# A change to a kernel

A Trainium2 kernel in raw Bass for eight cores. Each change is traced through the code before it is run; then its result is given, and at the end why.

## The inputs

From the reference program:

~~~python
D_MODEL = 2048
BATCH = 1
SEQ = 256
DEPTH = 1
NSA_HEADS = 16
NSA_KV_HEADS = 4
NSA_Q_PER_KV = NSA_HEADS // NSA_KV_HEADS
NSA_HEAD_DIM = 128
CMP_BLOCK = 32
CMP_STRIDE = 16
SLC_BLOCK = 64
SLC_TOP = 16
WINDOW = 512
Q_BLOCK = 128
ROPE_THETA = 500000.0
ROPE_DIM = NSA_HEAD_DIM // 4
SSM_D_INNER = D_MODEL
SSM_HEAD_DIM = 64
SSM_HEADS = SSM_D_INNER // SSM_HEAD_DIM
SSM_GROUPS = 4
SSM_HEADS_PER_GROUP = SSM_HEADS // SSM_GROUPS
SSM_STATE = 128
SSM_CONV = 4
SSM_CHUNK = 128
SSM_CONV_CH = SSM_D_INNER + 2 * SSM_GROUPS * SSM_STATE
PEER_HEADS = 8
PEER_N_KEYS = 128
PEER_N_EXPERTS = PEER_N_KEYS * PEER_N_KEYS
PEER_D_KEY = 256
PEER_TOPK = 16
TOKEN_BLOCK = 128
Q_COLS = NSA_HEADS * NSA_HEAD_DIM
KV_COLS = 3 * 2 * NSA_KV_HEADS * NSA_HEAD_DIM
NSA_GATE_COLS = 3 * NSA_HEADS
Z_COLS = SSM_D_INNER
XBC_COLS = SSM_CONV_CH
DT_COLS = SSM_HEADS
MERGE_COLS = 2 * D_MODEL
IN_SIZES = (Q_COLS, KV_COLS, NSA_GATE_COLS, Z_COLS, XBC_COLS, DT_COLS, MERGE_COLS)
EPS = 1e-6
~~~

The reference program's inputs, by name, type and shape, before any split over the cores:

~~~text
x: float32 [1, 256, 2048]
attn_norm: float32 [1, 2048]
w_in: float32 [1, 2048, 14416]
gate_bias: float32 [1, 2, 2048]
nsa_cmp_pos: float32 [1, 2, 32, 128]
nsa_cmp_w1: float32 [1, 2, 4096, 128]
nsa_cmp_b1: float32 [1, 2, 128]
nsa_cmp_w2: float32 [1, 2, 128, 128]
ssm_conv_w: float32 [1, 4, 3072]
ssm_conv_b: float32 [1, 3072]
ssm_dt_bias: float32 [1, 32]
ssm_a_log: float32 [1, 32]
ssm_d: float32 [1, 32]
ssm_norm: float32 [1, 2048]
w_branch_nsa: float32 [1, 2048, 2048]
w_branch_ssm: float32 [1, 2048, 2048]
w_out: float32 [1, 2048, 2048]
ffn_norm: float32 [1, 2048]
peer_w_q: float32 [1, 2048, 2048]
peer_sub_keys: float32 [1, 8, 2, 128, 128]
peer_u: float32 [1, 16384, 2048]
peer_v: float32 [1, 16384, 2048]
final_norm: float32 [2048]
~~~

## The kernel

This version passes the check below. Parts that the changes do not touch are left out, as marked.

~~~python
from contextlib import ExitStack
import numpy as np
import concourse.bass as bass
from concourse import mybir
from concourse.alu_op_type import AluOpType as ALU
ACT = mybir.ActivationFunctionType
AX = mybir.AxisListType
F32 = mybir.dt.float32
# ... lines 9 to 14 stand in the diff
KT = D // P
S = 256
ST = S // P
OWN = S // CORES
OWN_AT = S - OWN
J = P // OWN
COLS = D // J
EPS = 1e-6
NEG = -1e30
FLOOR = -3.0e38
HEADS, GROUPS, HD = 16, 4, 128
# ... lines 26 to 28 left out
NC = S // CS - CB // CS + 1
GN = GROUPS * NC
ROPE = HD // 4
THETA = 500000.0
SH, SHG, SPD = 32, 8, 64
CONV = 4
X_T, B_T = 16, 4
PH, NKEY, TOPK = 8, 128, 16
PASSES = PH // J
EXPERTS = PASSES * TOPK
PIECE = 2048
# ... lines 40 to 45 stand in the diff
T_MASK, T_CB, T_C01, T_TRI, T_QCOS, T_QSIN = 0, S, S + NC, S + 2 * NC, S + 2 * NC + ST * OWN, \
    S + 2 * NC + ST * OWN + ROPE // 2
T_END = T_QSIN + ROPE // 2
V_AN, V_CW, V_CBI, V_B1, V_POS, V_DTB, V_AL, V_D, V_W2 = 0, 16, 112, 136, 138, 202, 234, 266, 298
V_END = V_W2 + 2 * P
O_SN, O_FFN, O_FIN = range(3)
def stream_order():
    of = lambda kind, n=KT: [(kind, i) for i in range(n)]
    def spread_over(heavy, light):
# ... lines 55 to 72 left out
BEFORE_IN_BANK = {"mg0": "q", "c": "z", "mg1": "c", "bn": "mg0", "bs": "mg1", "wo": "bn", "wqa": "bs", "wqb": "wo"}
READ_BY = {"q": ("q_raw", 1), "z": ("z_ready", 1), "mg0": ("gate_ready", 1), "c": ("c_kept", 1), "mg1": ("gate_ready", 2),
           "bn": ("bn_gated", 1), "bs": ("bs_gated", 1), "wo": ("x2_ready", 1)}
FIRST_OUT = {"cmpk": 0, "cmpv": 4, "slck": 8, "wink": 12, "v": 16, "b": 20, "x": 24}
K_AT = {"cmpk": 0, "slck": 4, "wink": 8, "cmpv": 12}
def core_tables(core):
# ... lines 79 to 88 left out
    for st in range(ST):
        at = r[:, None] + st * P
        table[:, T_TRI + st * OWN:T_TRI + (st + 1) * OWN] = (at >= pad) & (at <= OWN_AT + np.arange(OWN)[None, :])
# ... lines 92 to 94 left out
    key_table = np.concatenate([np.tile(np.cos(ang), (2, 1)), np.concatenate([-np.sin(ang), np.sin(ang)])], axis=1)
# ... lines 96 to 99 left out
class Steps:
    def __init__(self, eng, sem):
        self.eng, self.sem, self.n = eng, sem, 0
    def mark(self, ins):
        self.n += 1
        ins.then_inc(self.sem, 1)
    def wait(self):
        self.eng.wait_ge(self.sem, self.n)
    def __call__(self, ins):
        self.mark(ins)
        self.wait()
    def apart(self, ins):
        self(ins)
        self.eng.nop(nofuse=True)
def build(nc, a):
    with ExitStack() as ctx:
        def sb(name, n, dt=F32, stack=ctx):
            return stack.enter_context(nc.sbuf_tensor(name + "_sb", [P, n], dt))
        def sem(name):
            return ctx.enter_context(nc.semaphore(name))
# ... lines 120 to 129 stand in the diff
        mT = sb("mT", ST * SH * OWN)
        vtok = sb("vtok", ST * 2 * 512)
        bT = kT[:, 0:B_T * S]
        conv_buf = sb("conv_buf", 2 * S)
        xs_buf = sb("xs_buf", 2 * S)
        c_T = sb("c_T", GROUPS * OWN)
        q_row, z_row, g0_row, g1_row, sq_row = (sb(n, COLS) for n in ("q_row", "z_row", "g0_row", "g1_row", "sq_row"))
        c_pre = q_row[:, 0:S]
        qT = sb("qT", 512)
        oT = qT
        late_rows = late[:, 0:4 * COLS]
        x2_row, h2_row, fT = (late[:, n * COLS:(n + 1) * COLS] for n in (4, 5, 6))
        kc, vc = sb("kc", GN), sb("vc", GROUPS * HD)
        dtT = conv_buf[:, 0:S]
        hid_row, hid = xs_buf[:, 0:P], xs_buf[:, P:P + 2 * GN]
        const, table, par = sb("const", C_END), sb("table", T_END), sb("par", V_END)
        dt_s = sb("dt_s", 64 * 9)
# ... lines 147 to 153 stand in the diff
        bank = [ctx.enter_context(nc.psum_tensor(f"bank{i}", [P, 512], F32)) for i in range(8)]
        ident, ones, tri, same = (const[:, c:c + P] for c in (C_IDENT, C_ONES, C_TRI, C_SAME))
        iota16 = const[:, C_IOTA:C_IOTA + 16]
        own_eye = ident[:, P - OWN:P]
        own_tri = table[:, T_TRI:T_TRI + ST * OWN]
        def own_par(k):
            return late_rows[:, k * COLS:(k + 1) * COLS]
        def slot_ap(n, width=PIECE):
            at = (n % SLOTS) * PIECE
            return ring[:, at:at + width]
        bias_rows = {"mg0": g0_row[0:J, :], "mg1": g1_row[0:J, :]}
        norm_rows = late[0:J, 4 * COLS:7 * COLS]
        own_sums = tok[:, 0:SH * OWN]
        placed = [tok[:, 2048:2048 + CB * GN], vtok[:, 0:CB * GN]]
        probs = [tok[:, b * 512:(b + 1) * 512] for b in range(2)]
        probs_T = [tok[:, 1024 + b * 512:1024 + (b + 1) * 512] for b in range(2)]
        cmp_probs, cmp_probs_T = tok[:, 2048:2048 + GN], tok[:, 2112:2112 + GROUPS * P]
        def sq_sum(c):
            return mT[:, (4 + c) * S:(5 + c) * S]
        def rot_tmp(n):
            return tok[0:ROPE, (n % 2) * 512:(n % 2 + 1) * 512]
# ... lines 175 to 183 stand in the diff
        v_step, a_step = sem("v_step"), sem("a_step")
        x_in = [sem(f"x_in{c}") for c in range(4)]
        E = {}
        def ev(name):
            if name not in E:
                E[name] = sem(name)
            return E[name]
        block = ctx.enter_context(nc.Block())
        def out_of(kind, i):
            return FIRST_OUT[kind] + i
        def lo_ap(n):
            at = (n % SLOTS) * PIECE
            return ring_lo[:, at:at + PIECE]
        def hi_of(m):
            return w_hi[:, (m % 2) * PIECE:(m % 2 + 1) * PIECE]
        def wait_used(eng, kind, i):
            eng.wait_ge(piece_used, AT[kind, i] + 1)
        def wait_product(eng, kind):
# ... lines 202 to 211 stand in the diff
            return (n - N_STREAM) // SLOTS + 1
        @block.sync
        def _(sp):
            for c in range(4):
                sp.dma_start(tok[:, c * 1024:(c + 1) * 1024], a["x_T"][:, c * 1024:(c + 1) * 1024]).then_inc(x_in[c], 16)
            for n, (kind, i) in enumerate(STREAM):
                if n >= SLOTS:
                    sp.wait_ge(piece_used, n - SLOTS + 1)
                width = KT * SMALL if kind == "small" else PIECE
                sp.dma_start(slot_ap(n, width), a[kind][i]).then_inc(landed[n % SLOTS], 16)
# ... lines 222 to 225 left out
        def _(pe):
            def use_piece(n):
                pe.wait_ge(landed[n % SLOTS], 16 * (n // SLOTS + 1))
# ... lines 229 to 233 left out
            def feature_tile(n, kind, i):
# ... lines 235 to 238 left out
                for part, (w, x) in enumerate(((hi, h_hi), (hi, h_lo), (lo, h_hi))):
                    if m == 0 and part == 1:
                        pe.wait_ge(ev("h_lo"), 4)
                    if part == 2:
                        pe.wait_ge(lo_ready, m + 1)
                    for k in range(KT):
                        if m == 0 and part == 0 and k % 4 == 0:
                            pe.wait_ge(ev("h_hi"), k // 4 + 1)
                        mm = pe.matmul(bank[o % 2][:, 0:S], w[:, k * P:(k + 1) * P], x[:, k * S:(k + 1) * S],
                                       start=(part == 0 and k == 0), stop=(part == 2 and k == KT - 1))
                mm.then_inc(piece_used, 1)
            def value_piece(n, i):
# ... lines 251 to 253 left out
                for part, (w, x) in enumerate(((hi, h_hi), (hi, h_lo), (lo, h_hi))):
                    if part == 2:
                        pe.wait_ge(lo_ready, m + 1)
                    for st in range(ST):
                        if quarter == 0 and part == 0:
                            wait_bank_read(out_of("v", 2 * b) + st)
                        for k in range(4):
                            kt = quarter * 4 + k
                            mm = pe.matmul(bank[st][:, :], x[:, kt * S + st * P:kt * S + (st + 1) * P],
                                           w[:, k * 512:(k + 1) * 512], start=(quarter == 0 and part == 0 and k == 0),
                                           stop=(quarter == 3 and part == 2 and k == 3))
# ... lines 265 to 267 left out
            def wait_own_bank_read(kind):
                if kind in BEFORE_IN_BANK:
                    name, count = READ_BY[BEFORE_IN_BANK[kind]]
                    pe.wait_ge(ev(name), count)
            def own_piece(n, kind, i, lhs, per=1):
                b, w, cols = own_bank(kind), slot_ap(n), COLS // per
# ... lines 274 to 276 left out
                for k in range(per):
                    kt = i * per + k
                    for j in range(J):
                        at = k * J * cols + j * cols
                        mm = pe.matmul(b[j * OWN:(j + 1) * OWN, 0:cols], lhs(kt), w[:, at:at + cols],
                                       start=(kt == 0), stop=(kt == KT - 1 and kind not in bias_rows))
# ... lines 283 to 328 left out
            def w1_piece(n, m):
# ... lines 330 to 333 left out
                for l in range(8):
                    at = m * 8 + l
# ... lines 336 to 339 left out
            def turn_hidden():
                pe.wait_ge(ev("hid_kept"), 2)
                pe.transpose(bank[6][:, 0:P], hid_row[:, :], ident).then_inc(ev("hid_turned"), 1)
# ... lines 343 to 360 left out
            def scores(g):
# ... lines 362 to 364 left out
                for b in range(2):
                    at = (K_AT[("slck", "wink")[b]] + g) * S
# ... lines 367 to 381 left out
            def attend(g):
# ... lines 383 to 385 left out
                for b in range(2):
                    for st in range(ST):
                        at = (b * ST + st) * 512 + g * P
# ... lines 389 to 400 left out
            def decay_sums():
# ... lines 402 to 405 left out
                pe.matmul(bank[4][:, 96:128], tri, dta[:, SH:2 * SH], start=False, stop=True).then_inc(ev("acs_sum"), 1)
# ... lines 407 to 451 left out
            def join_rows(x, out, done):
                pe.matmul(out[:, 0:1], same, x, start=True, stop=True).then_inc(done, 1)
            def turn_own_x(c):
                pe.wait_ge(x_in[c], 16)
                for q in range(KT // J):
                    at = (c * (KT // J) + q) * S
# ... lines 458 to 538 left out
            for i in range(KT):
# ... lines 540 to 543 left out
            for i in range(KT):
# ... lines 545 to 551 left out
            for s, kind in enumerate(("wqa", "wqb")):
                for i in range(8):
                    own_piece(AT[kind, i], kind, i, from_rows(fT), per=2)
                    if (kind, i) == ("wqa", 3):
                        for j in range(J):
                            rows = slice(j * OWN, (j + 1) * OWN)
                            pe.matmul(bank[(0, 1, 6, 7)[j]][:, :], same[rows, :], h2_row[rows, :], start=True, stop=True)\
# ... lines 559 to 566 left out
                for c in range(2):
                    for j in range(J):
                        at = ((s * J + j) * 2 + c) * NKEY
                        mm = pe.matmul(bank[5][j * OWN:(j + 1) * OWN, c * NKEY:(c + 1) * NKEY],
                                       qT[:, c * P + j * OWN:c * P + (j + 1) * OWN], sub_keys[:, at:at + NKEY],
                                       start=True, stop=True)
                mm.then_inc(ev("key_scores"), 1)
            pe.wait_ge(ev("h_rep_kept"), J)
            for j in range(J):
# ... lines 576 to 582 stand in the diff
                by_block = slot_ap(n).rearrange("p (h q j c) -> p h j q c", h=2, q=2, j=J)
# ... lines 584 to 598 stand in the diff
                pe.wait_ge(ev("x3_sq"), h + 1)
                mm = pe.matmul(bank[6][:, 0:1], same, stat[:, 80 + h:81 + h], start=(h == 0), stop=(h == 1))
                if h == 1:
                    mm.then_inc(ev("x3_sum"), 1)
            pe.wait_ge(ev("picked"), EXPERTS)
            for q in range(QUARTERS):
                last_quarter(q)
            join_half(0)
            join_half(1)
        @block.gpsimd
        def _(pool):
            pool.memset(ones, 1.0).then_inc(ev("shapes_made"), 1)
            pool.wait_ge(ev("shapes_made"), 1)
            pool.affine_select(ident, ones, pattern=[[-1, P]], compare_op=ALU.is_equal, fill=0.0, base=0,
                               channel_multiplier=1).then_inc(ev("shapes_made"), 1)
            pool.affine_select(tri, ones, pattern=[[1, P]], compare_op=ALU.is_ge, fill=0.0, base=0,
# ... lines 615 to 621 left out
            for c in range(4):
                pool.wait_ge(ev("h_ready"), c + 1)
                pool.tensor_copy(h_end[:, c * 256:(c + 1) * 256].rearrange("p (k t) -> p k t", k=4),
                                 tok[:, c * 1024:(c + 1) * 1024].rearrange("p (k t) -> p k t", k=4)[:, :, S - 64:S])\
# ... lines 626 to 630 left out
            for m, (kind, e) in enumerate(gathers):
                n = N_STREAM + m
                if kind == "u" and e % TOPK == 0:
                    pool.wait_ge(ev("expert_ready"), e // TOPK + 1)
                if m < SLOTS:
                    pool.wait_ge(piece_used, n - SLOTS + 1)
                else:
                    last_kind, last = gathers[m - SLOTS]
                    pool.wait_ge(ev("u_used" if last_kind == "u" else "v_used"), last + 1)
# ... lines 640 to 649 stand in the diff
                        .then_inc(gathered[n % SLOTS], 16)
        @block.scalar
        def _(act):
            st = Steps(act, a_step)
            act.dma_start(par[:, :], a["par"]).then_inc(ev("par_in"), 16)
            def copy(out, x):
                return act.activation(out, x, ACT.Copy)
            def root(src, count):
                act.wait_ge(ev(src), count)
                act.activation(stat[:, 2:3], stat[:, 1:2], ACT.Sqrt).then_inc(ev(src + "_root"), 1)
            for c in range(4):
                act.wait_ge(x_in[c], 16)
                act.activation(kT[:, c * 1024:(c + 1) * 1024], tok[:, c * 1024:(c + 1) * 1024], ACT.Square)\
# ... lines 663 to 666 left out
            act.activation(mT[:, S:2 * S], mT[:, 0:S], ACT.Sqrt).then_inc(ev("x_root"), 1)
            def split_hi(m):
                n = AT[HEAVY[m]]
                act.wait_ge(landed[n % SLOTS], 16 * (n // SLOTS + 1))
                if m >= 2:
                    wait_used(act, *HEAVY[m - 2])
                copy(hi_of(m), slot_ap(n)).then_inc(hi_ready, 1)
            split_hi(0)
            for c in range(4):
                act.wait_ge(ev("h_ready"), c + 1)
                copy(h_hi[:, c * 1024:(c + 1) * 1024], tok[:, c * 1024:(c + 1) * 1024]).then_inc(ev("h_hi"), 1)
            act.wait_ge(ev("own_x_turned"), 4)
            copy(own_x[:, :], bank[4][:, :]).then_inc(ev("own_x_kept"), 1)
            def keep_dt():
                wait_used(act, "small", 0)
                copy(dtT[:, :], bank[6][:, 0:S]).then_inc(ev("dt_kept"), 1)
                act.activation(gate[:, 0:12], bank[5][:, 0:12], ACT.Sigmoid).then_inc(ev("gates"), 1)
            def keep_tile(kind, i):
# ... lines 685 to 687 left out
                at = (K_AT[kind] + i) * S
                copy(kT[:, at:at + S], bank[out_of(kind, i) % 2][:, 0:S]).then_inc(tile_kept, 1)
            def keep_values(b):
                wait_used(act, "v", 4 * b + 3)
                for t in range(ST):
                    copy(vtok[:, (b * ST + t) * 512:(b * ST + t + 1) * 512], bank[t][:, :]).then_inc(tile_kept, 1)
# ... lines 694 to 704 left out
            def keep_x(i):
                act.wait_ge(ev("x_turned"), i + 1)
                copy(tok[:, :].rearrange("p (s f) -> p s f", s=ST)[:, :, i * P:(i + 1) * P],
                     bank[4 + i % 2][:, 0:S].rearrange("p (s f) -> p s f", s=ST)).then_inc(ev("x_kept"), 1)
            def exp_scores(g):
                act.wait_ge(ev("scored"), g + 1)
                for b in range(2):
                    part = probs[g % 2][:, b * S:(b + 1) * S]
                    act.activation(part, part, ACT.Exp, bias=stat[:, 16 + g * 2 + b:17 + g * 2 + b],
                                   accum_out=stat[:, 32 + g * 2 + b:33 + g * 2 + b]).then_inc(ev("exps"), 1)
            def keep_probs(g):
# ... lines 716 to 718 left out
                copy(probs_T[g % 2], bank[6][:, :]).then_inc(ev("probs_kept"), 1)
# ... lines 720 to 722 left out
            def keep_norms():
                for n in range(3):
                    act.wait_ge(ev("norm_spread"), n + 1)
                    copy(own_par(n), bank[(0, 1, 6)[n]][:, :]).then_inc(ev("norm_kept"), 1)
            for n, (kind, i) in enumerate(STREAM[:AT["bs", 0]]):
# ... lines 728 to 741 left out
                elif (kind, i) == ("q", 15):
                    wait_product(act, "q")
                    copy(q_row[:, :], own_bank("q")[:, :]).then_inc(ev("q_raw"), 1)
# ... lines 745 to 747 left out
                elif (kind, i) == ("c", 3):
                    wait_product(act, "c")
                    copy(c_pre[:, :], own_bank("c")[:, 0:S]).then_inc(ev("c_kept"), 1)
                if (kind, i) == ("slck", 1):
                    act.wait_ge(ev("dt_in"), 1)
                    act.activation(dt_s[:, 192:256], dt_s[:, 128:192], ACT.Exp, scale=-1.0).then_inc(ev("dt_exp"), 1)
                    act.activation(dt_s[:, 256:288], par[:, V_AL:V_AL + SH], ACT.Exp).then_inc(ev("dt_exp"), 1)
                elif (kind, i) == ("wink", 0):
                    wait_used(act, "w1", 3)
                    act.wait_ge(ev("hid_cleared"), 1)
                    for c in range(2):
                        rows = slice(c * 64, c * 64 + GN)
                        copy(hid_row[rows, :], bank[7][rows, 0:P]).then_inc(ev("hid_kept"), 1)
                    for t in range(ST):
                        act.wait_ge(ev("seg_ready"), t + 1)
                        half = mT[:, t * SH * OWN:(t + 1) * SH * OWN]
                        act.activation(half, half, ACT.Exp).then_inc(ev("decay"), 1)
                elif (kind, i) == ("wink", 2):
                    act.wait_ge(ev("hid_turned"), 1)
                    for c in range(2):
                        act.activation(hid[:, c * GN:(c + 1) * GN], bank[6][:, c * 64:c * 64 + GN], ACT.Gelu,
                                       bias=par[:, V_B1 + c:V_B1 + c + 1]).then_inc(ev("hid_ready"), 1)
                elif (kind, i) == ("v", 0):
                    act.wait_ge(ev("kc_done"), 1)
                    copy(kc[:, :], bank[7][:, 0:GN]).then_inc(ev("kc_kept"), 1)
                    act.wait_ge(ev("vc_done"), 1)
                    copy(vc[0:NC, :], bank[6][0:NC, :]).then_inc(ev("vc_kept"), 1)
                elif (kind, i) == ("mg0", 15):
                    gate_of("mg0", g0_row[:, :], 1)
                elif (kind, i) == ("v", 7):
                    act.wait_ge(ev("cmp_scored"), 1)
                    for g in range(GROUPS):
                        part = cmp_probs[:, g * NC:(g + 1) * NC]
                        act.activation(part, part, ACT.Exp, bias=stat[:, 48 + g:49 + g],
                                       accum_out=stat[:, 56 + g:57 + g]).then_inc(ev("cmp_exps"), 1)
                    exp_scores(0)
                elif (kind, i) == ("b", 0):
                    exp_scores(1)
                    act.wait_ge(ev("cmp_turned"), 1)
                    copy(cmp_probs_T[0:NC, :], bank[6][0:NC, :]).then_inc(ev("cmp_probs_kept"), 1)
# ... lines 788 to 797 left out
                elif (kind, i) == ("x", 2):
                    act.wait_ge(ev("attended"), GROUPS)
                    copy(oT[:, :], bank[7][:, :]).then_inc(ev("o_kept"), 1)
# ... lines 801 to 814 left out
            copy(fT, bank[4][:, :]).then_inc(ev("f_kept"), 1)
            act.wait_ge(ev("merged_turned"), 1)
            wait_product(act, "bs")
            copy(fT, bank[5][:, :]).then_inc(ev("f_kept"), 1)
# ... lines 819 to 821 left out
            copy(fT, bank[4][:, :]).then_inc(ev("f_kept"), 1)
            for j in range(J):
                act.wait_ge(ev("h_rep"), j + 1)
                copy(h_rep[:, j * COLS:(j + 1) * COLS], bank[(0, 1, 6, 7)[j]][:, :]).then_inc(ev("h_rep_kept"), 1)
            for s, kind in enumerate(("wqa", "wqb")):
                wait_product(act, kind)
                copy(q_row[:, 0:2 * P], own_bank(kind)[:, 0:2 * P]).then_inc(ev("pq_kept"), 1)
                act.wait_ge(ev("pq_turned"), s + 1)
                if s == 1:
                    act.wait_ge(ev("key_scores"), s)
                copy(qT[:, 0:2 * P], bank[4][:, 0:2 * P]).then_inc(ev("pqT_kept"), 1)
# ... lines 833 to 845 stand in the diff
                act.activation(sq_row[:, h * S:(h + 1) * S], bank[h][:, 0:S], ACT.Square,
                               accum_out=stat[:, 80 + h:81 + h]).then_inc(ev("x3_sq"), 1)
            root("x3_var", 1)
        @block.vector
        def _(v):
            st = Steps(v, v_step)
            def inverse_root(var, root, tmp, out):
                st(v.reciprocal(out, root))
                st(v.tensor_tensor(tmp, out, out, ALU.mult))
                st(v.tensor_tensor(tmp, tmp, var, ALU.mult))
                st(v.tensor_scalar(tmp, tmp, -0.5, 1.5, ALU.mult, ALU.add))
                st(v.tensor_tensor(out, out, tmp, ALU.mult))
            def row_rstd(total, n, name):
                v.tensor_scalar(stat[:, 1:2], total, 1.0 / n, EPS, ALU.mult, ALU.add).then_inc(ev(name), 1)
# ... lines 860 to 864 left out
            st(v.tensor_reduce(same[:, 0:OWN], ident.rearrange("p (j t) -> p t j", j=J), AX.X, ALU.add))
            v.tensor_copy(same[:, OWN:P].rearrange("p (j t) -> p j t", j=J - 1),
                          same[:, 0:OWN].unsqueeze(1).broadcast_to([P, J - 1, OWN])).then_inc(ev("same_made"), 1)
            for c in range(4):
                v.wait_ge(ev("sq_ready"), c + 1)
                v.tensor_reduce(sq_sum(c), kT[:, c * 1024:(c + 1) * 1024].rearrange("p (k t) -> p t k", k=4), AX.X, ALU.add)\
# ... lines 871 to 873 left out
                for k in range(4 * c, 4 * c + 4):
                    st.mark(v.tensor_scalar(tok[:, k * S:(k + 1) * S], tok[:, k * S:(k + 1) * S],
# ... lines 876 to 878 left out
            v.tensor_scalar(mT[:, 0:S], bank[7][:, 0:S], 1.0 / D, EPS, ALU.mult, ALU.add).then_inc(ev("x_var"), 1)
            v.wait_ge(ev("x_var"), 1)
            v.wait_ge(ev("x_root"), 1)
            r1 = mT[:, 3 * S:4 * S]
            inverse_root(mT[:, 0:S], mT[:, S:2 * S], mT[:, 2 * S:3 * S], r1)
            def split_h(c):
                v.wait_ge(ev("h_hi"), c + 1)
                at = slice(c * 1024, (c + 1) * 1024)
                v.tensor_tensor(h_lo[:, at], tok[:, at], h_hi[:, at].bitcast(F32), ALU.subtract).then_inc(ev("h_lo"), 1)
            def split_lo(m):
                n = AT[HEAVY[m]]
                v.wait_ge(hi_ready, m + 1)
                v.tensor_tensor(lo_ap(n), slot_ap(n), hi_of(m).bitcast(F32), ALU.subtract).then_inc(lo_ready, 1)
            for c in range(4):
                x = tok[:, c * 1024:(c + 1) * 1024].rearrange("p (k t) -> p k t", k=4)
                v.tensor_tensor(x, x, r1.unsqueeze(1).broadcast_to([P, 4, S]), ALU.mult).then_inc(ev("h_ready"), 1)
# ... lines 895 to 902 left out
            def dt_bias():
                v.wait_ge(ev("dt_turned"), 1)
                st(v.tensor_tensor(by_tile(dt), by_tile(bank[4][:, 0:64]),
                                   par[:, V_DTB:V_DTB + SH].unsqueeze(1).broadcast_to([P, ST, SH]), ALU.add))
                st(v.tensor_scalar(s_, dt, -1.0, None, ALU.mult))
                v.tensor_tensor(mag, dt, s_, ALU.max).then_inc(ev("dt_in"), 1)
            def softplus():
                v.wait_ge(ev("dt_exp"), 2)
                st(v.tensor_scalar(s_, u, 2.0, None, ALU.add))
# ... lines 912 to 914 left out
                st(v.tensor_scalar(acc, s2, 1.0 / 17, 1.0 / 15, ALU.mult, ALU.add))
# ... lines 916 to 935 left out
            def segments():
                v.wait_ge(ev("own_acs"), 1)
                for t in range(ST):
                    for half in range(2):
                        h0 = half * SH // 2
                        at = t * SH * OWN + half * 512
# ... lines 942 to 953 left out
            def rope_k(n):
                if n == 0:
# ... lines 956 to 958 left out
                    v.wait_ge(ev("h_lo"), 4)
# ... lines 960 to 971 left out
                v.tensor_tensor(k, k, other, ALU.add).then_inc(ev("k_roped"), 1)
            def place(c):
# ... lines 974 to 980 left out
                for r in range(CB // CS):
                    pos = par[:, V_POS + c * CB + r * CS:V_POS + c * CB + (r + 1) * CS]
                    for g in range(GROUPS):
                        ins = v.tensor_tensor(out[:, r * CS:(r + 1) * CS, g, :], chunks[:, :, g, r:r + NC],
                                              pos.unsqueeze(2).broadcast_to([P, CS, NC]), ALU.add)
                ins.then_inc(ev("placed"), 1)
            def rope_q():
# ... lines 988 to 998 left out
                v.tensor_tensor(x2, tmp[:, 2], tmp[:, 3], ALU.add).then_inc(ev("q_roped"), 1)
# ... lines 1000 to 1004 left out
            def cmp_score():
# ... lines 1006 to 1010 left out
                v.tensor_reduce(stat[:, 48:52], c3, AX.X, ALU.max, negate=True).then_inc(ev("cmp_scored"), 1)
# ... lines 1012 to 1021 left out
            def score(g):
# ... lines 1023 to 1029 left out
                v.tensor_reduce(stat[:, 16 + 2 * g:18 + 2 * g], p3, AX.X, ALU.max, negate=True).then_inc(ev("scored"), 1)
            def prob(g):
# ... lines 1032 to 1036 left out
                v.tensor_tensor(p3, p3, w.unsqueeze(2).broadcast_to([P, 2, S]), ALU.mult).then_inc(ev("probs"), 1)
            def conv(tile, n, o):
# ... lines 1039 to 1046 left out
                for back in range(1, CONV):
                    ins = v.scalar_tensor_tensor(out[:, back:S], u[:, 0:S - back], w(CONV - 1 - back), out[:, back:S],
# ... lines 1049 to 1052 left out
            def conv_c():
                v.wait_ge(ev("c_turned"), 1)
                for g in range(GROUPS):
                    tile = X_T + B_T + g
                    out, at = c_T[:, g * OWN:(g + 1) * OWN], (g % 2) * P + (g // 2) * 64 + OWN
# ... lines 1058 to 1065 left out
            def mixing():
# ... lines 1067 to 1076 left out
                for t in range(ST):
                    m = mT[:, t * SH * OWN:(t + 1) * SH * OWN].rearrange("p (g h t) -> p g h t", g=GROUPS, h=SHG)
                    ins = v.tensor_tensor(m, m, cb[:, t * P:(t + 1) * P].rearrange("p (g t) -> p g t", g=GROUPS)
# ... lines 1080 to 1084 left out
                last = mT[:, (ST - 1) * SH * OWN:ST * SH * OWN]
                v.tensor_tensor(last, last, skip, ALU.add).then_inc(ev("m_ready"), 1)
# ... lines 1087 to 1140 left out
            v.tensor_tensor(g0_row[:, :], g0_row[:, :], own_bank("bn")[:, :], ALU.mult).then_inc(ev("bn_gated"), 1)
# ... lines 1142 to 1154 left out
            v.tensor_tensor(g1_row[:, :], g1_row[:, :], g0_row[:, :], ALU.add).then_inc(ev("merged"), 1)
            wait_product(v, "wo")
            v.wait_ge(ev("own_x_kept"), 1)
            v.tensor_tensor(x2_row, own_bank("wo")[:, :], own_x[:, :], ALU.add).then_inc(ev("x2_ready"), 1)
            v.wait_ge(ev("x2_ready"), 1)
            v.tensor_tensor_reduce(out=sq_row[:, :], in0=x2_row, in1=x2_row, scale=1.0, scalar=0.0,
                                   op0=ALU.mult, op1=ALU.add, accum_out=stat[:, 0:1]).then_inc(ev("x2_sq"), 1)
# ... lines 1162 to 1165 left out
            sc, sc2, cand, cand2, eq, eq2 = (top[:, n * 256:(n + 1) * 256] for n in range(6))
            sv, sif = top[:, 1536:1568], top[:, 1568:1600]
            si = top[:, 1600:1632].bitcast(U32)
            best, pos = top[:, 1632:1648], top[:, 1648:1664].bitcast(U32)
            pa, pb = top[:, 1664:1680].bitcast(U32), top[:, 1680:1696].bitcast(U32)
            paf, pbf = top[:, 1696:1712], top[:, 1712:1728]
            key0, key1, total = top[:, 1728:1744], top[:, 1744:1760], top[:, 1760:1761]
            mat = lambda x: x.rearrange("p (k a) -> p k a", k=TOPK)
            rows = lambda x: x.unsqueeze(2).broadcast_to([P, TOPK, TOPK])
            cols = lambda x: x.unsqueeze(1).broadcast_to([P, TOPK, TOPK])
            def choose(s):
# ... lines 1177 to 1182 left out
                for x, y, val, at in halves:
                    st.mark(v.max(val[:, 0:8], x))
                st.wait()
                v.nop(nofuse=True)
                for x, y, val, at in halves:
                    st.mark(v.max_index(at[:, 0:8], val[:, 0:8], x))
                    st.mark(v.match_replace(y, val[:, 0:8], x, FLOOR))
                st.wait()
                v.nop(nofuse=True)
                for x, y, val, at in halves:
                    st.mark(v.max(val[:, 8:16], y))
                st.wait()
                v.nop(nofuse=True)
                for x, y, val, at in halves:
                    st.mark(v.max_index(at[:, 8:16], val[:, 8:16], y))
                st.apart(v.tensor_tensor(mat(cand), rows(sv[:, 0:16]), cols(sv[:, 16:32]), ALU.add))
                st.mark(v.tensor_copy(sif, si))
                st.apart(v.max(best[:, 0:8], cand))
                st.mark(v.max_index(pos[:, 0:8], best[:, 0:8], cand))
# ... lines 1202 to 1204 left out
                st.mark(v.tensor_scalar(pa, pos, 4, None, ALU.logical_shift_right))
                st(v.tensor_scalar(pb, pos, 15, None, ALU.bitwise_and))
                st.mark(v.tensor_copy(paf, pa))
                st(v.tensor_copy(pbf, pb))
                both = ((paf, eq, key0), (pbf, eq2, key1))
                for place_, e, _ in both:
                    st.mark(v.tensor_tensor(mat(e), rows(place_), cols(iota16), ALU.is_equal))
                st.wait()
                for c, (_, e, _) in enumerate(both):
                    st.mark(v.tensor_tensor(mat(e), mat(e), cols(sif[:, c * 16:(c + 1) * 16]), ALU.mult))
                st.wait()
                for _, e, key in both:
                    st.mark(v.tensor_reduce(key, mat(e), AX.X, ALU.add))
# ... lines 1218 to 1223 stand in the diff
                    for q in range(QUARTERS):
                        ins = v.tensor_scalar(last_rows[:, q:q + 1], total, float(QUARTERS), float(q), ALU.mult, ALU.add)
                    ins.then_inc(ev("last_rows_ready"), 1)
                g = choice_gate[:, s * TOPK:(s + 1) * TOPK]
                v.tensor_scalar(g, best, best[:, 0:1], None, ALU.subtract).then_inc(ev("choice_in"), 1)
# ... lines 1229 to 1235 stand in the diff
                v.tensor_tensor_reduce(out=slot_ap(n), in0=slot_ap(n), in1=h_rep, scale=1.0, scalar=0.0,
# ... lines 1237 to 1255 stand in the diff
                                        ALU.mult))
            v.wait_ge(ev("x3_sum"), 1)
            v.tensor_scalar(stat[:, 1:2], bank[6][:, 0:1], 1.0 / D, EPS, ALU.mult, ALU.add).then_inc(ev("x3_var"), 1)
            v.wait_ge(ev("x3_var"), 1)
            v.wait_ge(ev("x3_var_root"), 1)
            var, y, tmp = stat[:, 1:2], stat[:, 4:5], stat[:, 3:4]
            st(v.reciprocal(y, stat[:, 2:3]))
# ... lines 1263 to 1269 stand in the diff
    return w.reshape(KT // per, per, P, -1).transpose(0, 2, 1, 3).reshape(KT // per, P, -1)
def columns(x):
    return x.reshape(-1, P).T
def spread(x):
    return np.broadcast_to(x, (P, x.shape[-1]))
def lay_out(x, attn_norm, w_in, gate_bias, nsa_cmp_pos, nsa_cmp_w1, nsa_cmp_b1, nsa_cmp_w2, ssm_conv_w, ssm_conv_b,
            ssm_dt_bias, ssm_a_log, ssm_d, ssm_norm, w_branch_nsa, w_branch_ssm, w_out, ffn_norm, peer_w_q,
            peer_sub_keys, peer_u, peer_v, final_norm):
    at = np.cumsum([0, HEADS * HD, 6 * GROUPS * HD, 3 * HEADS, D, (X_T + 2 * B_T) * P, SH, 2 * D])
    q, kv, gates, z, xbc, dt, merge = (w_in[0][:, at[n]:at[n + 1]] for n in range(7))
# ... lines 1280 to 1282 left out
    par = np.concatenate([
        columns(attn_norm[0]), cw.transpose(2, 1, 0).reshape(P, -1), columns(ssm_conv_b[0]), nsa_cmp_b1[0].T,
        nsa_cmp_pos[0].transpose(2, 0, 1).reshape(P, 2 * CB), spread(ssm_dt_bias[0]), spread(ssm_a_log[0]),
        spread(ssm_d[0]), nsa_cmp_w2[0].transpose(1, 0, 2).reshape(P, 2 * P)], axis=1)
    assert par.shape[1] == V_END
    shared = {
        "small": row_tiles(np.concatenate([dt, gates], axis=1), KT),
# ... lines 1290 to 1292 left out
        "w1": nsa_cmp_w1[0].reshape(2, 4, 8, P, P).transpose(1, 3, 2, 0, 4).reshape(4, P, PIECE),
# ... lines 1294 to 1299 left out
        "peer_v": peer_v[0].reshape(-1, J, QUARTERS, P).transpose(0, 2, 1, 3).reshape(-1, D),
        "sub_keys": peer_sub_keys[0].transpose(3, 0, 1, 2).reshape(P, 2 * PH * NKEY),
        "par": par,
        "blocks": (np.arange(J)[:, None] == np.arange(P)[None, :] // OWN).astype(np.float32),
        "row_par": np.concatenate([p.reshape(J, COLS) for p in (gate_bias[0, 0], gate_bias[0, 1], ssm_norm[0], ffn_norm[0],
                                                                final_norm)], axis=1),
# ... lines 1306 to 1308 left out
    for core in range(CORES):
        table, key_table = core_tables(core)
        seen = np.concatenate([np.zeros((OWN_AT - core * OWN, D), np.float32), x[0][:(core + 1) * OWN]])
        each.append({"x": np.ascontiguousarray(seen.T.reshape(KT, P, S).transpose(1, 0, 2).reshape(P, KT * S)),
# ... lines 1313 to 1315 left out
def kernel(**inputs):
# ... lines 1317 to 1322 left out
    a.update({n: d[n] for n in ("par", "peer_u", "peer_v", "sub_keys", "row_par", "table", "key_table", "blocks")})
# ... lines 1324 to 1329 left out
~~~

## The check

Each version is built for the chip and then run in the instruction-level simulator with its race detector on. The run must end, and the outputs must be finite and agree with the reference within bounds. A version can fail by a data race, a semaphore race, a deadlock, NaN or inf, wrong values, a read of memory that it has not written, or a refusal by the build. The simulator fills memory that was never written with NaN and refuses most reads of bytes that still belong to an earlier tile. The race detector takes semaphore waits and drains, with what follows from them, as order. Queue order serves between TensorE's matmuls and transposes, except in the row-tile case below; on another engine it does not order a compute instruction's write after an earlier compute instruction's read, whatever the distance. It also counts as data races, when nothing orders them, two engines on one PSUM bank and 32-partition quadrant, reads included; two matmuls from different row tiles of one tiling mode into one bank and quadrant; and two Pool instructions in which different Q7 cores both read or both write the same 16 partitions, the cores being counted from each operand's start partition. A wait on an engine's compute instruction covers its earlier compute instructions. Most reads of SBUF or PSUM bytes last written under another tensor's name are refused, padding included.

## Change 1, to the kernel above

~~~diff
--- before.py
+++ after.py
@@ -9,6 +9,8 @@
 F32R = mybir.dt.float32r
 U32 = mybir.dt.uint32
 I32 = mybir.dt.int32
+I16 = mybir.dt.int16
+BF16 = mybir.dt.bfloat16
 P = 128
 CORES = 8
 D = 2048
@@ -40,6 +42,10 @@
 SLOTS = 9
 SMALL = SH + 3 * HEADS
 QUARTERS, QUARTER = 4, 512
+SHARED = EXPERTS - 2
+LEAD = 12
+PICKS = 16
+PARTS = 3
 AFTER_X = 10
 C_IDENT, C_ONES, C_TRI, C_SAME, C_IOTA = 0, P, 2 * P, 3 * P, 4 * P
 C_END = C_IOTA + 16
@@ -120,10 +126,11 @@
         with ExitStack() as as_rounded:
             ring_lo = sb("ring_lo", SLOTS * PIECE, F32R, as_rounded)
             h_hi = sb("h_hi", KT * S, F32R, as_rounded)
+            w_hi = sb("w_hi", 2 * PIECE, F32R, as_rounded)
+            h_lo = sb("h_lo", KT * S, F32R, as_rounded)
         ring = sb("ring", SLOTS * PIECE)
         late = sb("late", KT * S)
-        w_hi = sb("w_hi", 2 * PIECE, F32R)
-        h_lo = sb("h_lo", KT * S, F32R)
+        equal = [sb(f"equal{n}", 4 * PIECE, BF16) for n in range(2)]
         h_end = sb("h_end", KT * 64)
         tok = sb("tok", ST * D)
         kT = sb("kT", KT * S)
@@ -147,7 +154,13 @@
         key_table, blocks = sb("key_table", 2 * S), sb("blocks", P)
         stat = sb("stat", 160)
         own_x = sb("own_x", COLS)
-        pick = sb("pick", 4 * OWN)
+        pick = g0_row
+        id_f, id_low, weight = sb("id_f", EXPERTS), sb("id_low", EXPERTS), sb("weight", EXPERTS)
+        rest, count = sb("rest", 2 * EXPERTS), sb("count", EXPERTS)
+        v_rows = sb("v_rows", EXPERTS, I32)
+        parts = sb("parts", PARTS * EXPERTS, BF16)
+        shares = sb("shares", 4 * PARTS * OWN, BF16)
+        tri_short = sb("tri_short", P, BF16)
         gate = sb("gate", 64)
         expert, last_rows = sb("expert", EXPERTS, I32), sb("last_rows", QUARTERS, I32)
         dot, act_row, choice_gate = sb("dot", EXPERTS), sb("act_row", EXPERTS), sb("choice_gate", EXPERTS)
@@ -175,9 +188,11 @@
         h_rep = kT[:, 0:D]
         top = kT[:, D:2 * D]
         sub_keys = vtok
+        ids_diag = [tok[:, s * 2048:(s + 1) * 2048] for s in range(PASSES)]
+        ids_all = mT[:, 0:EXPERTS * P // 2].bitcast(I16)
+        unread = top.bitcast(BF16)
         landed = [sem(f"landed{k}") for k in range(SLOTS)]
         gathered = [sem(f"gathered{k}") for k in range(SLOTS)]
-        last_in = [sem(f"last_in{q}") for q in range(QUARTERS)]
         piece_used = sem("piece_used")
         hi_ready, lo_ready = sem("hi_ready"), sem("lo_ready")
         tile_kept = sem("tile_kept")
@@ -202,10 +217,17 @@
             wait_used(eng, kind, LAST[kind])
         def own_bank(kind):
             return bank[BANK_OF[kind]]
-        gathers = [("u", 0)]
-        for e in range(1, EXPERTS):
-            gathers += [("u", e), ("v", e - 1)]
-        gathers.append(("v", EXPERTS - 1))
+        gathers = [("u", e) for e in range(LEAD)]
+        for e in range(EXPERTS):
+            gathers.append(("v", e))
+            if e + LEAD < EXPERTS:
+                gathers.append(("u", e + LEAD))
+        def pick_ap(e):
+            return pick[:, (e % PICKS) * OWN:(e % PICKS + 1) * OWN]
+        def share_ap(e):
+            return shares[:, (e % 4) * PARTS * OWN:(e % 4 + 1) * PARTS * OWN]
+        def sum_ap(e):
+            return bank[2 + e // 5][:, (e % 5) * PARTS * OWN:(e % 5 + 1) * PARTS * OWN]
         def gather_no(kind, e):
             return N_STREAM + gathers.index((kind, e))
         def gather_round(n):
@@ -576,7 +598,22 @@
                 for h in range(2):
                     pe.matmul(bank[h][j * OWN:(j + 1) * OWN, 0:S], ident[:, j * OWN:(j + 1) * OWN],
                               x2_row[:, h * S:(h + 1) * S], start=True, stop=False)
-            for e in range(EXPERTS - 1):
+            def spread_ids(p):
+                pe.wait_ge(ev("ids_diag"), p + 1)
+                for c in range(4):
+                    n = p * 4 + c
+                    if n >= 2:
+                        pe.wait_ge(ev("ids_kept"), n - 1)
+                    pe.matmul(bank[6 + n % 2][:, :], ones, ids_diag[p][:, c * 512:(c + 1) * 512], start=True, stop=True)\
+                      .then_inc(ev("ids_spread"), 1)
+            def push(e):
+                pe.wait_ge(ev("equal_made"), e + 1)
+                pe.wait_ge(ev("shares_made"), e + 1)
+                for later in range(e, SHARED):
+                    mm = pe.matmul(sum_ap(later), equal[e % 2][:, (later - e) * P:(later - e + 1) * P], share_ap(e),
+                                   start=(e == 0 and later % 5 == 0), stop=True, skip_group_check=True)
+                mm.then_inc(ev("pushed"), 1)
+            def add_rows(e):
                 n = gather_no("v", e)
                 pe.wait_ge(gathered[n % SLOTS], 16 * gather_round(n))
                 pe.wait_ge(ev("picked"), e + 1)
@@ -584,15 +621,24 @@
                 for h in range(2):
                     for j in range(J):
                         mm = pe.matmul(bank[h][j * OWN:(j + 1) * OWN, 0:S].rearrange("p (q c) -> p q c", q=2),
-                                       pick[:, (e % 4) * OWN:(e % 4 + 1) * OWN], by_block[:, h, j], start=False, stop=False)
+                                       pick_ap(e), by_block[:, h, j], start=False, stop=False)
                 mm.then_inc(ev("v_used"), 1)
+            spread_ids(0)
+            spread_ids(1)
+            for e in range(LEAD - 2):
+                push(e)
+            for e in range(EXPERTS - 1):
+                add_rows(e)
+                if e + LEAD - 2 < SHARED:
+                    push(e + LEAD - 2)
             def last_quarter(q):
                 e = EXPERTS - 1
-                pe.wait_ge(last_in[q], 16)
+                n = gather_no("v", e) + q
+                pe.wait_ge(gathered[n % SLOTS], 16 * gather_round(n))
                 for j in range(J):
                     at = q * QUARTER + j * P
                     mm = pe.matmul(bank[q // 2][j * OWN:(j + 1) * OWN, (q % 2) * P:(q % 2 + 1) * P],
-                                   pick[:, (e % 4) * OWN:(e % 4 + 1) * OWN], slot_ap(gather_no("v", e))[:, at:at + P],
+                                   pick_ap(e), slot_ap(gather_no("v", e))[:, at:at + P],
                                    start=False, stop=(q % 2 == 1))
                 mm.then_inc(ev("quarter_done"), 1)
             def join_half(h):
@@ -640,10 +686,19 @@
                 if (kind, e) == ("v", EXPERTS - 1):
                     pool.wait_ge(ev("last_rows_ready"), 1)
                     for q in range(QUARTERS):
+                        if q > 0:
+                            last_kind, last = gathers[m + q - SLOTS]
+                            pool.wait_ge(ev("u_used" if last_kind == "u" else "v_used"), last + 1)
                         pool.indirect_dma_start(slot_ap(n)[:, q * QUARTER:(q + 1) * QUARTER], None,
                                                 a["peer_v"].rearrange("e (q c) -> (e q) c", q=QUARTERS),
                                                 bass.IndirectOffsetOnAxis(ap=last_rows[:, q:q + 1], axis=0))\
-                            .then_inc(last_in[q], 16)
+                            .then_inc(gathered[(n + q) % SLOTS], 16)
+                elif kind == "v" and e < SHARED:
+                    pool.wait_ge(ev("v_rows_ready"), e + 1)
+                    pool.indirect_dma_start(slot_ap(n), None, a["peer_v"],
+                                            bass.IndirectOffsetOnAxis(ap=v_rows[:, e:e + 1], axis=0),
+                                            bounds_check=NKEY * NKEY - 1, oob_is_err=False)\
+                        .then_inc(gathered[n % SLOTS], 16)
                 else:
                     pool.indirect_dma_start(slot_ap(n), None, a["peer_" + kind],
                                             bass.IndirectOffsetOnAxis(ap=expert[:, e:e + 1], axis=0))\
@@ -833,13 +888,45 @@
                 if s == 0:
                     act.wait_ge(ev("choice_in"), 1)
                     act.activation(choice_gate[:, 0:TOPK], choice_gate[:, 0:TOPK], ACT.Exp).then_inc(ev("choice_exp"), 1)
-            for e in range(EXPERTS):
-                if e == EARLY:
-                    act.wait_ge(ev("choice_in"), 2)
-                    act.activation(choice_gate[:, TOPK:2 * TOPK], choice_gate[:, TOPK:2 * TOPK], ACT.Exp)\
-                       .then_inc(ev("choice_exp"), 1)
+            def act_of(e):
                 act.wait_ge(ev("u_used"), e + 1)
                 act.activation(act_row[:, e:e + 1], dot[:, e:e + 1], ACT.Gelu).then_inc(ev("acted"), 1)
+            def weight_parts(e):
+                part = lambda n: parts[:, e * PARTS + n:e * PARTS + n + 1]
+                left = [weight[:, e:e + 1], rest[:, 2 * e:2 * e + 1], rest[:, 2 * e + 1:2 * e + 2]]
+                act.wait_ge(ev("acted"), e + 1)
+                act.wait_ge(ev("gates_kept"), e // TOPK + 1)
+                st(act.activation(left[0], act_row[:, e:e + 1], ACT.Copy, scale=choice_gate[:, e:e + 1]))
+                for n in range(PARTS - 1):
+                    st(copy(part(n), left[n]))
+                    st(act.activation(left[n + 1], part(n), ACT.Identity, bias=left[n], scale=-1.0))
+                copy(part(PARTS - 1), left[PARTS - 1]).then_inc(ev("parts_ready"), 1)
+            def keep_ids(p):
+                for c in range(4):
+                    n = p * 4 + c
+                    act.wait_ge(ev("ids_spread"), n + 1)
+                    copy(ids_all[:, n * 512:(n + 1) * 512], bank[6 + n % 2][:, :]).then_inc(ev("ids_kept"), 1)
+            def count_equal(e):
+                act.wait_ge(ev("equal_made"), e + 1)
+                n = (SHARED - e) * P
+                act.activation(unread[:, 0:n], equal[e % 2][:, 0:n], ACT.Copy, accum_out=count[:, e:e + 1])\
+                   .then_inc(ev("counted"), 1)
+            def weigh(e):
+                act_of(e)
+                if e < SHARED:
+                    weight_parts(e)
+            weigh(0)
+            act.wait_ge(ev("choice_in"), 2)
+            act.activation(choice_gate[:, TOPK:2 * TOPK], choice_gate[:, TOPK:2 * TOPK], ACT.Exp)\
+               .then_inc(ev("choice_exp"), 1)
+            keep_ids(0)
+            keep_ids(1)
+            weigh(1)
+            weigh(2)
+            for e in range(SHARED):
+                if e + 3 < EXPERTS:
+                    weigh(e + 3)
+                count_equal(e)
             act.activation(stat[:, 5:6], ones[:, 0:1], ACT.Sqrt)
             for h in range(2):
                 act.wait_ge(ev("quarter_done"), 2 * h + 2)
@@ -1218,6 +1305,7 @@
                 st.wait()
                 v.scalar_tensor_tensor(expert[:, s * TOPK:(s + 1) * TOPK], key0, float(NKEY), key1, ALU.mult, ALU.add)\
                  .then_inc(ev("expert_ready"), 1)
+                st(v.scalar_tensor_tensor(id_f[:, s * TOPK:(s + 1) * TOPK], key0, float(NKEY), key1, ALU.mult, ALU.add))
                 if s == PASSES - 1:
                     st(v.scalar_tensor_tensor(total, key0[:, TOPK - 1:TOPK], float(NKEY), key1[:, TOPK - 1:TOPK],
                                               ALU.mult, ALU.add))
@@ -1229,7 +1317,44 @@
                 v.wait_ge(ev("choice_exp"), s + 1)
                 st(v.tensor_reduce(total, g, AX.X, ALU.add))
                 st(v.reciprocal(total, total))
-                st(v.tensor_scalar(g, g, total, None, ALU.mult))
+                v.tensor_scalar(g, g, total, None, ALU.mult).then_inc(ev("gates_kept"), 1)
+                v.wait_ge(ev("gates_kept"), s + 1)
+            def diag_of_ids(s):
+                ids = id_f[:, s * TOPK:(s + 1) * TOPK]
+                st.mark(v.tensor_scalar(id_low[:, s * TOPK:(s + 1) * TOPK], ids, float(NKEY * NKEY), None, ALU.subtract))
+                v.tensor_tensor(ids_diag[s].rearrange("p (k q) -> p k q", k=TOPK),
+                                ident.unsqueeze(1).broadcast_to([P, TOPK, P]), ids.unsqueeze(2).broadcast_to([P, TOPK, P]),
+                                ALU.mult).then_inc(ev("ids_diag"), 1)
+            def compare(e):
+                if e == 0:
+                    v.wait_ge(ev("ids_kept"), 4 * PASSES)
+                if e >= 2:
+                    v.wait_ge(ev("pushed"), e - 1)
+                    v.wait_ge(ev("counted"), e - 1)
+                n = (SHARED - e) * P
+                st(v.tensor_scalar(equal[e % 2][:, 0:n], ids_all[:, e * P:e * P + n], id_f[:, e:e + 1], None, ALU.is_equal))
+                v.tensor_tensor(equal[e % 2][:, 0:P], equal[e % 2][:, 0:P], tri_short[:, :], ALU.mult)\
+                 .then_inc(ev("equal_made"), 1)
+            def row_or_none(e):
+                v.wait_ge(ev("counted"), e + 1)
+                v.scalar_tensor_tensor(v_rows[:, e:e + 1], count[:, e:e + 1], float(NKEY * NKEY), id_low[:, e:e + 1],
+                                       ALU.mult, ALU.add).then_inc(ev("v_rows_ready"), 1)
+            def share_out(e):
+                v.wait_ge(ev("parts_ready"), e + 1)
+                if e >= 4:
+                    v.wait_ge(ev("pushed"), e - 3)
+                part = parts[:, e * PARTS:(e + 1) * PARTS]
+                v.tensor_tensor(share_ap(e).rearrange("p (n t) -> p n t", n=PARTS),
+                                same[:, 0:OWN].unsqueeze(1).broadcast_to([P, PARTS, OWN]),
+                                part.unsqueeze(2).broadcast_to([P, PARTS, OWN]), ALU.mult).then_inc(ev("shares_made"), 1)
+            def pick_sum(e):
+                v.wait_ge(ev("pushed"), e + 1)
+                v.wait_ge(ev("counted"), e + 1)
+                if e >= PICKS:
+                    v.wait_ge(ev("v_used"), e - PICKS + 1)
+                st(v.tensor_reduce(pick_ap(e), sum_ap(e).rearrange("p (n t) -> p t n", n=PARTS), AX.X, ALU.add))
+                v.scalar_tensor_tensor(pick_ap(e), count[:, e:e + 1].broadcast_to([P, OWN]), 1.0, pick_ap(e),
+                                       ALU.is_equal, ALU.mult).then_inc(ev("picked"), 1)
             def u_dot(e):
                 n = gather_no("u", e)
                 v.wait_ge(gathered[n % SLOTS], 16 * gather_round(n))
@@ -1237,19 +1362,31 @@
                                        op0=ALU.mult, op1=ALU.add, accum_out=dot[:, e:e + 1]).then_inc(ev("u_used"), 1)
             def pick_own(e):
                 v.wait_ge(ev("acted"), e + 1)
-                if e >= 4:
-                    v.wait_ge(ev("v_used"), e - 3)
-                v.tensor_scalar(pick[:, (e % 4) * OWN:(e % 4 + 1) * OWN], same[:, 0:OWN], act_row[:, e:e + 1],
+                v.wait_ge(ev("v_used"), e - PICKS + 1)
+                v.tensor_scalar(pick_ap(e), same[:, 0:OWN], act_row[:, e:e + 1],
                                 choice_gate[:, e:e + 1], ALU.mult, ALU.mult).then_inc(ev("picked"), 1)
+            st.mark(v.tensor_copy(tri_short[:, :], tri))
             choose(0)
+            diag_of_ids(0)
             v.wait_ge(ev("h_rep_kept"), J)
-            for e in range(EXPERTS):
-                if e == EARLY:
-                    choose(1)
-                u_dot(e)
+            u_dot(0)
+            choose(1)
+            diag_of_ids(1)
+            u_dot(1)
+            u_dot(2)
+            for e in range(SHARED):
+                if e + 3 < EXPERTS:
+                    u_dot(e + 3)
                 if e > 0:
-                    pick_own(e - 1)
-            pick_own(EXPERTS - 1)
+                    row_or_none(e - 1)
+                compare(e)
+                if e > 0:
+                    pick_sum(e - 1)
+                share_out(e)
+            row_or_none(SHARED - 1)
+            pick_sum(SHARED - 1)
+            for e in range(SHARED, EXPERTS):
+                pick_own(e)
             for h in range(2):
                 v.wait_ge(ev("x3_sq"), h + 1)
                 st.mark(v.tensor_tensor(x2_row[:, h * S:(h + 1) * S], bank[h][:, 0:S], own_par(O_FIN)[:, h * S:(h + 1) * S],
@@ -1263,7 +1400,6 @@
             st(v.scalar_tensor_tensor(tmp, y, var, y, ALU.mult, ALU.mult))
             st(v.tensor_scalar(tmp, tmp, -0.5, 1.5, ALU.mult, ALU.add))
             v.tensor_scalar(h2_row, x2_row, y, tmp, ALU.mult, ALU.mult).then_inc(ev("out_ready"), 1)
-EARLY = 3
 def feature_tiles(w):
     return w.reshape(KT, P, -1, P).transpose(2, 1, 0, 3).reshape(-1, P, KT * P)
 def row_tiles(w, per):
~~~

### Trace

1. Hunks in order.
 - New dtypes I16 and BF16. Constants SHARED=30, LEAD=12, PICKS=16, PARTS=3.
 - `w_hi` and `h_lo` move into `as_rounded`; two bf16 `equal` tensors are added.
 - `pick` becomes `g0_row`; small tensors `id_f` to `tri_short` are added.
 - Views `ids_diag` (tok), `ids_all` (mT as int16) and `unread` (top as bf16). `last_in` is removed.
 - New gather order and the helpers `pick_ap`, `share_ap`, `sum_ap` (banks 2 to 7).
 - PE: `spread_ids`, `push`, `add_rows`, and the last quarters on `gathered`.
 - Pool: quarter waits and the bounds-checked gather.
 - ACT: `weight_parts`, `keep_ids`, `count_equal`, new loop.
 - DVE: `id_f`, `gates_kept`, `diag_of_ids`, `compare`, `row_or_none`, `share_out`, `pick_sum`, new loop. EARLY goes.

2. Space. Before the small tensors, in bytes per partition: ring 73728, late 16384, equal 32768, h_end 4096, tok 16384, kT 16384, mT 8192, vtok 8192, conv_buf and xs_buf 4096, c_T 512, five rows 10240, qT 2048, kc 240, vc 2048. That is 195312.
 const 2112, table 1528, par 2216, dt_s 2304, key_table 2048, blocks 512, stat 640, own_x 2048, gate 256, expert 128, last_rows 16, dot/act_row/choice_gate 384 bring 209504.
 New: 128+128+128+256+128+128+192+768+256 = 2112, giving 211616. Rounding each tensor up to 32 bytes adds about 64.
 The Trainium skill's SBUF page gives about 208 KiB usable, 212992. It fits with about 1.3 KiB left.

3. Aliasing. `ring_lo`, `h_hi`, `w_hi`, `h_lo` lie over `ring`, `late`, `equal0`, `equal1`: each `equal` is 8192*2 = 16384 bytes, matching `w_hi` and `h_lo`. Is anything read under the wrong name? `compare(e)` writes `equal[e % 2][:, 0:n]` with n=(30-e)*128, 3840 at most. `push` reads (later-e)*128 up to the same n, and `count_equal` reads 0:n. Every read is of bytes just written under that name. The heavy matmuls that read the old tensors precede PE events DVE waited for long before.

4. Reused views. `pick` needs 16*32 = 512 = COLS; `g0_row` was last read for `merged`, well before the `wo` product that DVE waits on. `ids_all` is 4096 int16 in mT's 2048 words, and 16383 fits int16. `ids_diag` covers tok 0:4096; the attention and SSM reads there precede the PE results already awaited. `unread` takes at most 1920 words of `top`. Can ACT overwrite `top` while `choose(1)` uses it? `count_equal(0)` waits `equal_made` 1, issued after `choose(1)`, and a wait covers earlier DVE work. Closed.

5. Meaning. `ones` times the diagonal gives `ids_all[p, k*128+q]` = id of row q, choice k. `equal` compares these with `id_f[p,e]`; its first block is multiplied by `tri`, which keeps q>=p if its left-out multiplier is -1. `count` is 1 exactly at the last occurrence among choices below 30. `push` carries all shares of an expert to that occurrence.
 `count*16384 + id - 16384` is id when count is 1, and at least 16384 otherwise, beyond `bounds_check` 16383. Float rounding at large counts cannot bring it back. `pick_sum` multiplies by (count == 1), so skipped rows get zero. Choices 30 and 31 use `pick_own` and the plain gather.

6. Could a skipped row hold NaN or foreign bytes, since 0*NaN is NaN? The first v gather is m=12, and u0 to u11 have filled all 9 slots through `ring`. Stale rows are u products or older rows, finite and under one name. Closed by `LEAD = 12` exceeding SLOTS.

7. PSUM. `sum_ap`: 5*96 = 480 columns per bank, e=29 in bank 7. On e=0, start falls on later 0,5,...,25, the first write in each bank; the other columns find cleared bits and overwrite, then accumulate. The skill's PSUM page allows this pattern for disjoint columns.
 Is `spread_ids` in banks 6 and 7 still being read? `push(0)` waits `equal_made`, behind `ids_kept` 8. `key_scores` in bank 5 was read by `choose(1)`, also covered. Bank 4 was copied before the key products.

8. Does DVE read `sum_ap(e-1)` while PE pushes into the same bank? Example e=2: `pick_sum(1)` reads bank 2 after `pushed` 2. `push(2)` writes bank 2 but waits `shares_made` 3, and `share_out(2)` follows `pick_sum(1)` in the DVE stream. The same holds at e=29 in bank 7. Banks 0 and 1 carry `add_rows`, with no other reader until `quarter_done`. `join_half` returns to bank 6 after `picked` 32. No collision.

9. Reuse of buffers. `compare(e)` waits `pushed` e-1 and `counted` e-1, so both readers of `equal` from e-2 are done. `share_out(e)` waits `pushed` e-3, for the slot of e-4. `pick_sum(16)` waits `v_used` 1. Successive writes of `unread`: `equal_made` e+1 follows `row_or_none(e-1)`, which waits `counted` e, so `count_equal(e-1)` is complete. `id_low` is only marked, but `st` in `compare(0)` waits past it before `row_or_none(0)`. The `parts` steps but the last each wait on themselves; DVE waits for the last at `parts_ready`.

10. Deadlock, start. `choose(1)` needs `choice_exp` 2, after `weigh(0)`, which needs `u_dot(0)` and `gates_kept` 1: both earlier. `keep_ids` needs `ids_diag` 2, then PE; DVE goes on through u1, u2, u3 to `compare(0)`. `count_equal(e-1)` stands behind `weigh(e+2)`, needing `u_dot(e+2)` of iteration e-1, before `row_or_none(e-1)`. No cycle.

11. Deadlock, middle. v_e is m=12+2e, u_(12+e) is m=13+2e. u16 (m=21) waits gathers[12]=v0 used. `add_rows(0)` stands after `push(9)`, enabled in DVE iteration 9, while `u_dot(16)` is iteration 13. v5 (m=22) waits u12 used, iteration 9; `push(15)` follows `add_rows(5)` and is needed in iteration 16. End: v20 (m=52) waits u27; v28 (m=60) waits u31, dotted in iteration 28; v31 waits v22. All precede their need.

12. Last quarters: m=63, q=1..3 wait gathers[55..57]=v23..v25 used. The increment goes to `gathered[(n+q)%9]`, and the PE wait is 16*((63+q)//9+1) = 128. Seven gathers of that residue came earlier, giving 112, so only the quarter completes it. Each quarter has its own semaphore.

13. Operands. The push matmul is bf16 by bf16 into fp32. `spread_ids` is fp32 with 512 columns. ACT copies PSUM to int16 in SBUF. Accumulators and the reduction output are fp32. `scale=` and `bias=` are [P,1] operands, which the skill's ScalarE page permits as pointers; it does not spell out limits for Copy, where only scale is used, while the bias goes to Identity. DVE inputs all start at partition 0, and each instruction has one PSUM tensor at most. Three bf16 parts hold 24 bits, enough for the weights.

14. No fault was found. The riskiest new access is the PSUM read in `pick_sum(e-1)` beside `push(e)`, closed by `pe.wait_ge(ev("shares_made"), e + 1)` with `share_out` after `pick_sum`. What remains is operand acceptance and the tight space. The forecast is a pass.

Verdict before the run: it passes the check (chance of passing: 77 in 100).

### Result

The version passed the check.

## Why change 1 passed

A near version failed with a semaphore race:

~~~text
SemaphoreRace: PE (I-4497) waits for semaphore $111 gathered2 >= 112, which can be met by Pool (I-4873) (incremented it to 112) and also by Pool (I-4915) (incremented it to 128): on hardware the wait may pass after either.
~~~

From that version to this one:

~~~diff
--- before.py
+++ after.py
@@ -687,4 +687,7 @@
                     pool.wait_ge(ev("last_rows_ready"), 1)
                     for q in range(QUARTERS):
+                        if q > 0:
+                            last_kind, last = gathers[m + q - SLOTS]
+                            pool.wait_ge(ev("u_used" if last_kind == "u" else "v_used"), last + 1)
                         pool.indirect_dma_start(slot_ap(n)[:, q * QUARTER:(q + 1) * QUARTER], None,
                                                 a["peer_v"].rearrange("e (q c) -> (e q) c", q=QUARTERS),
~~~

The version holds because no two gathers in flight count on one `gathered` semaphore.

The last expert's four quarter gathers no longer have `last_in`. Each now adds 16 to `gathered[(n + q) % SLOTS]`. Gather 63 is v31, so quarter 1 uses the semaphore of gather 55 (v23), quarter 2 that of 56 (v24) and quarter 3 that of 57 (v25). Those earlier gathers bring the count to 112, for which PE waits in `add_rows`; the quarter brings it to 128.

The added `pool.wait_ge(ev("u_used" if last_kind == "u" else "v_used"), last + 1)` makes Pool wait for `v_used` 24, 25 and 26. PE raises those only after its wait for 112 has passed. Quarter 0 is covered by the existing wait on gather 54 (v22).

Without these lines Pool had waited only for v22. The message shows a PE wait for `gathered2 >= 112` that a Pool increment to 112 or one to 128 can meet. Only the four quarters bring a `gathered` count to 128, and quarter 0 is covered, so it names one of v23 to v25 against its quarter; `N_STREAM` is not printed, so which one stays open.

The deciding rule is the message's. The Trainium skill's DMA page gives the hardware reason: increments of a second DMA in flight can fill the first one's count.

The trace in hindsight. The forecast was right. Step 12 decided it: it read the waits as v23 to v25 and counted seven earlier gathers, 112, then 128. Recounted, 55, 56 and 57 are v23, v24 and v25, and 16 * (64 // 9 + 1) is 128. It showed that only the quarter completes 128, but did not say that the waits also protect PE's earlier wait for 112, which is what the near version broke. The end of step 5 is loose: only choice 30 takes its `peer_v` row by the plain gather, while choice 31 takes its row by the four quarter gathers of step 12. Step 5 rests on the left-out multiplier of `tri`, and step 2 guesses the rounding. The result settles, for this check, the tight space and the operand acceptance left open in step 14. Chip behaviour is not run.

To carry over. When a DMA moves from its own semaphore to one that earlier DMAs also count on, check that its increment is ordered after the consumer's wait for the previous count, or after the increments which that wait counts, as well as that the new total is right.
